# A change to a kernel

A Trainium2 kernel in Tile. Each change is traced through the code before it is run; then its result is given, and at the end why.

## The inputs

From the reference program:

~~~python
D_MODEL = 1024
BATCH = 1
SEQ = 1024
DEPTH = 2
DEEPNORM_ALPHA = (2 * DEPTH) ** 0.25
DEEPNORM_BETA = (8 * DEPTH) ** -0.25
LN_EPS = 1e-5
N_EVEN = (DEPTH + 1) // 2
N_ODD = DEPTH // 2
GDN_HEADS = D_MODEL // 256
GDN_KDIM = 128
GDN_VDIM = 128
GDN_W = GDN_HEADS * GDN_VDIM
CONV_K = 4
GDN_CHUNK = 64
S5_W = D_MODEL // 2
S5_GROUP_CH = 16
S5_GROUPS = S5_W // S5_GROUP_CH
S5_STATE = 64
MIX_W = GDN_W + S5_W
IN_AB = 4 * GDN_W + 2 * GDN_HEADS + S5_W
ATTN_HEAD_DIM = 64
ATTN_HEADS = D_MODEL // ATTN_HEAD_DIM
DILATED_CONFIGS = ((128, 1), (512, 4), (2048, 16))
MOE_GROUPS = 4
EXPERTS_PER_GROUP = 8
N_EXPERTS = MOE_GROUPS * EXPERTS_PER_GROUP
EXPERT_FF = D_MODEL // 2
MOE_TOP_K = 2
MOE_BLOCK = 128
kernel_name = "hybrid_gdn_s5_dilated_hmoe_trunk"
~~~

The reference program's inputs, by name, type and shape:

~~~text
x: float32 [1, 1024, 1024]
w_in_ab: float32 [1, 1024, 2568]
conv_qkv: float32 [1, 4, 1536]
gdn_a_log: float32 [1, 4]
gdn_dt_bias: float32 [1, 4]
gdn_norm: float32 [1, 128]
s5_lam_re: float32 [1, 32, 64]
s5_lam_im: float32 [1, 32, 64]
s5_log_dt: float32 [1, 32]
s5_b_re: float32 [1, 32, 64, 16]
s5_b_im: float32 [1, 32, 64, 16]
s5_c_re: float32 [1, 32, 16, 64]
s5_c_im: float32 [1, 32, 16, 64]
s5_d: float32 [1, 512]
s5_w_glu: float32 [1, 512, 512]
w_out_ab: float32 [1, 1024, 1024]
w_qkv_c: float32 [1, 1024, 3072]
w_out_c: float32 [1, 1024, 1024]
ln_mix_g: float32 [2, 1024]
ln_mix_b: float32 [2, 1024]
router_group_w: float32 [2, 1024, 4]
router_group_b: float32 [2, 4]
router_expert_w: float32 [2, 1024, 32]
router_expert_b: float32 [2, 32]
moe_w_gate: float32 [2, 32, 1024, 512]
moe_w_up: float32 [2, 32, 1024, 512]
moe_w_down: float32 [2, 32, 512, 1024]
ln_ffn_g: float32 [2, 1024]
ln_ffn_b: float32 [2, 1024]
~~~

## The kernel

This version passes the check below. Parts that the changes do not touch are left out, as marked.

~~~python
import math
from contextlib import nullcontext
import numpy as np
import concourse.bass as bass
import concourse.tile as tile
from concourse import mybir
from concourse.bass import ds
F32 = mybir.dt.float32
F32R = mybir.dt.float32r
BF16 = mybir.dt.bfloat16
I32 = mybir.dt.int32
AF = mybir.ActivationFunctionType
OP = mybir.AluOpType
# ... lines 14 to 18 left out
KT = 8
NE = 32
# ... lines 21 to 28 left out
BLOCKS = 24
# ... lines 30 to 34 left out
LAT = {"k": 6.9, "norm": 6.96, "dec": 9.17, "lt": 2, "x": 31.32, "t0": 0.9, "a": 0.96, "p": 1.6, "o": 0.43, "kb": 6.9,
       "nw": 0.81, "vn": 0.47, "sq": 1.2, "s": 0.65, "u": 6, "sx": 8.84, "sy": 3.6, "sw": 2}
# ... lines 37 to 44 left out
def _layout():
    j = np.arange(128)[:, None]
    i = np.arange(128)[None, :]
    f = {
        "ident": j == i,
# ... lines 50 to 74 left out
    shared = ("ident", "ones", "pref4", "pref32", "eidx", "tokv", "ridx", "pidx", "half", "keyb")
# ... lines 76 to 97 left out
    }
WAIT = object()
MM = 0.22
def weave(trunk, *streams):
    now, ready = 0.0, {s: 0.0 for s in streams}
    ahead, gate = [], None
    info = mybir.DependencyInfo(mybir.DependencyClass.NoSync, mybir.DependencyReason.DATA)
    while ready:
        for s in [s for s in ready if ready[s] <= now]:
            trunk.last = None
            v = next(s, None)
            if v is None:
                del ready[s]
                break
            if v is not WAIT:
                if trunk.last is not None:
                    if s is not streams[-1]:
                        ahead.append((now, trunk.last))
                    else:
                        while ahead and ahead[0][0] < now - SLACK:
                            gate = ahead.pop(0)[1]
                        if gate is not None:
                            trunk.tc.add_manual_dep(trunk.last, gate.name, info, reason="fills a gap")
                now += v[0]
                ready[s] = now + v[1]
                break
        else:
            now = min(ready[s] for s in ready if ready[s] > now)
class Trunk:
    def __init__(self, tc, I, out):
        self.tc, self.nc, self.I, self.out = tc, tc.nc, I, out
        self.cf = [None, None]
    def pool(self, name, bufs=1, psum=False, side=None):
        kw = {"space": PSUM} if psum else {}
        if side:
            kw["side"] = side
        return self.tc.tile_pool(name=name, bufs=bufs, reuse_waits="tile", **kw)
    def dram(self, name, shape, dt=F32):
        return self.nc.dram_tensor(name, shape, dt, kind="Internal").ap()
    def mm(self, *args, **kw):
        self.last = self.nc.tensor.matmul(*args, **kw).ins
    def tr(self, *args):
        self.last = self.nc.tensor.transpose(*args).ins
    def bank(self, name, tag):
        return self.ps.tile([128, 512], F32, name=name, tag=tag, bufs=self.banks[tag])
    def consts(self, i, p):
        self.cf[i] = p.tile([128, CF_AT["all"][i]], F32, name=f"cf{i}")
        self.nc.sync.dma_start(self.cf[i], self.I[f"cf{i}"])
    def c(self, k):
        i, o, n = CF_AT[k]
        return self.cf[i][:, o:o + n]
    def bcast_rows(self, tl, src, n):
        return self.nc.sync.dma_start(tl, bass.AP(tensor=src.tensor, offset=src.offset, ap=[[0, 128], [1, n]]))
    def row_stats(self, wk, r):
        nc = self.nc
        st = wk.tile([128, 2, 6], F32, name="ln_st", tag="ln_st", bufs=3)
        for a in range(2):
            nc.vector.bn_stats(st[:, a], r[:, a * 512:(a + 1) * 512])
        mv = wk.tile([128, 9], F32, name="ln_mv", tag="ln_mv", bufs=3)
        nc.vector.bn_aggr(mv[:, 0:2], st.rearrange("p a b -> p (a b)"))
        nc.vector.tensor_scalar(mv[:, 2:3], mv[:, 1:2], LN_EPS, None, op0=OP.add)
        nc.vector.tensor_scalar(mv[:, 8:9], mv[:, 0:1], -1.0, None, op0=OP.mult)
        self.rsqrt(mv[:, 2:3], mv[:, 3:8])
        return mv
    def rsqrt(self, v, w):
        self.nc.scalar.activation(w[:, 0:1], v, AF.Sqrt)
        self.newton(v, w)
    def newton(self, v, w):
        nc = self.nc
        s, r, q, n, o = (w[:, i:i + 1] for i in range(5))
        nc.vector.reciprocal(r, s)
        nc.vector.scalar_tensor_tensor(q, r, v, r, op0=OP.mult, op1=OP.mult)
        nc.vector.tensor_scalar(n, q, -0.5, 1.5, op0=OP.mult, op1=OP.add)
        nc.vector.tensor_mul(o, r, n)
    def layer_norm(self, r, mv, g, b):
        nc = self.nc
        last = nc.scalar.activation(r, r, AF.Identity, bias=mv[:, 8:9])
        nc.vector.scalar_tensor_tensor(r, r, mv[:, 7:8], g, op0=OP.mult, op1=OP.mult)
        return last, nc.vector.tensor_tensor(r, r, b, op=OP.add)
    def router_weights(self, l, wk, wp, ps):
# ... lines 178 to 183 stand in the diff
        rb = wp.tile([128, 36], F32, name="orb", bufs=1)
        self.bcast_rows(rb, self.I["rb"][l], 36)
        sw = wp.tile([128, 2, 36], F32, name="osw", bufs=1)
        for i, w in ((1, wb), (0, wr)):
            nc.vector.tensor_tensor(w, wr, gb[:, i, :, None].to_broadcast([128, KT, 36]), op=OP.mult)
            nc.vector.tensor_reduce(sw[:, i], w.rearrange("p k n -> p n k"), axis=AX.X, op=OP.add)
        p = ps.tile([128, 512], F32, name="lgW", tag="m")
        nc.tensor.matmul(p[:, :72], self.ones, sw.rearrange("p i n -> p (i n)"), start=True, stop=True)
# ... lines 192 to 204 stand in the diff
    def route(self, t0, t1, R, lg, first, wk, ps):
        nc = self.nc
        n = t1 - t0
        ts = slice(t0, t1)
        i = [0]
        if t0 == 0:
            R["pt"] = ps.tile([128, 512], F32, name="ptab", tag="ptab", bufs=1)
        def T(shape, dt=F32):
            i[0] += 1
            return wk.tile([128, 4, *shape], dt, name=f"rt{i[0]}", tag=f"rt{i[0]}", bufs=1)[:, :n]
        def bc(ap, w):
            return ap[:, :, None].to_broadcast([128, n, w])
        def top(src, m, pref, out, op):
            w = src.shape[2]
            nc.vector.tensor_reduce(m, src, axis=AX.X, op=OP.max)
            eq, mx = T([w]), T([])
            if n == 1:
                nc.vector.scalar_tensor_tensor(eq[:, 0], src[:, 0], m, self.c(pref), op0=OP.is_equal, op1=OP.mult)
            else:
                nc.vector.tensor_tensor(eq, src, bc(m, w), op=OP.is_equal)
                nc.vector.tensor_tensor(eq, eq, self.c(pref)[:, None, :].to_broadcast([128, n, w]), op=OP.mult)
            nc.vector.tensor_reduce(mx, eq, axis=AX.X, op=OP.max)
            nc.vector.tensor_tensor(out, eq, bc(mx, w), op=op)
        M = [R["M"][:, k, ts] for k in range(2)]
        others, el = T([4]), T([NE])
        top(lg[:, ts, 0:4], R["max"][:, 0, ts], "pref4", others, OP.not_equal)
        nc.vector.scalar_tensor_tensor(
            el.rearrange("p t (g e) -> p t g e", g=4), others[:, :, :, None].to_broadcast([128, n, 4, 8]), -1e30,
            lg[:, ts, 4:36].rearrange("p t (g e) -> p t g e", g=4), op0=OP.mult, op1=OP.add)
        top(el, R["max"][:, 1, ts], "pref32", M[0], OP.is_equal)
        nc.vector.scalar_tensor_tensor(el, M[0], -3e38, el, op0=OP.mult, op1=OP.add)
        top(el, R["max"][:, 2, ts], "pref32", M[1], OP.is_equal)
        Mb = T([NE], BF16)
        nc.vector.tensor_tensor(Mb, M[0], M[1], op=OP.add)
        pr = ps.tile([128, 512], F32, name="rank", tag="rank", bufs=1)
        terms = [(0, self.triu, Mb)]
        if t0:
            terms.append((0, self.onesb, R["acc"][:, None, :].to_broadcast([128, n, NE])))
        for j in range(n - 1):
            terms.append((j + 1, self.onesb, Mb[:, j:j + 1].to_broadcast([128, n - 1 - j, NE])))
        for q, (j, w, x) in enumerate(terms):
            nc.tensor.matmul(pr[:, j * NE:n * NE], w, x, start=(q == 0), stop=(q == len(terms) - 1))
        vals = T([2, 2, NE], BF16)
        tokv = self.c("tokv").rearrange("p (a t k) -> p a t k", a=2, k=2)
        for k in range(2):
            for part in range(2):
                nc.vector.tensor_tensor(vals[:, :, k, part], M[k],
                                        tokv[:, part, ts, k:k + 1].to_broadcast([128, n, NE]), op=OP.mult)
        rank = pr[:, :n * NE].rearrange("p (t e) -> p t e", e=NE)
        for k in range(2):
            pk = T([NE])
            rk = R["rk"][:, k, ts]
            if n == 1:
                nc.vector.tensor_tensor_reduce(out=pk[:, 0], in0=rank[:, 0], in1=M[k][:, 0], scale=1.0, scalar=0.0,
                                               op0=OP.mult, op1=OP.add, accum_out=rk)
            else:
                nc.vector.tensor_tensor(pk, rank, M[k], op=OP.mult)
                nc.vector.tensor_reduce(rk, pk, axis=AX.X, op=OP.add)
# ... lines 263 to 269 stand in the diff
                                     stop=(t1 == NT and k + part == 2))
        if t1 < NT:
            a = wk.tile([128, NE], BF16, name="acc", tag=f"acc{t0}", bufs=1)
            acc = T([NE])[:, 0]
            nc.vector.tensor_reduce(acc, Mb.rearrange("p t e -> p e t"), axis=AX.X, op=OP.add)
            if t0:
                nc.vector.tensor_tensor(a, acc, R["acc"], op=OP.add)
            else:
                nc.vector.tensor_copy(a, acc)
            R["acc"] = a
            return
        assert n == 1
        cnt = pr[:, 256:256 + NE]
        nc.tensor.matmul(cnt, self.onesb, R["acc"], start=True, stop=False)
        nc.tensor.matmul(cnt, self.onesb, Mb[:, 0], start=False, stop=True)
        none = T([NE])[:, 0]
        nc.vector.tensor_scalar(none, cnt, self.c("pidx"), float(BIG), op0=OP.is_le, op1=OP.mult)
        fx = slice(0, FIXED)
        nc.vector.tensor_tensor(first[:, 0, fx], pt[:, fx], none[:, fx], op=OP.add)
        R["end"] = nc.vector.tensor_scalar(first[:, 1, fx], first[:, 0, fx], 1, None, op0=OP.logical_shift_right)
        nc.vector.tensor_tensor(R["tab"], pt, none, op=OP.add)
        nc.vector.tensor_copy(R["cnt"], cnt)
    def sort(self, ov, first, small, order, wk, ps):
        nc = self.nc
        w = wk.tile([NE, 256], F32, name="osort", tag="ovw", bufs=1)
        key, hot, tmp, tab = w[:, 0:32], w[:, 32:64], w[:, 64:96], w[:, 128:256]
        kp, rank = w[:, 96:97], w[:, 97:98]
        ident = self.ident[:NE, :NE]
        nc.vector.scalar_tensor_tensor(key, ov[:NE, 0], float(NE), self.c("keyb")[:NE], op0=OP.mult, op1=OP.add)
        nc.vector.tensor_tensor(tmp, key, ident, op=OP.mult)
        nc.vector.tensor_reduce(kp, tmp, axis=AX.X, op=OP.add)
        nc.vector.tensor_scalar(tmp, key, kp, None, op0=OP.is_gt)
        nc.vector.tensor_reduce(rank, tmp, axis=AX.X, op=OP.add)
        nc.vector.tensor_scalar(hot, self.c("ridx")[:NE, :NE], rank, None, op0=OP.is_equal)
        p = ps.tile([128, 512], F32, name="soP", tag="m")
        nc.tensor.transpose(p[:NE, :128], ov[:, 2], self.ident)
        nc.vector.tensor_copy(tab, p[:NE, :128])
        p = ps.tile([128, 512], F32, name="soQ", tag="m")
        nc.tensor.matmul(p[0:1, 64:96], self.c("pidx")[:NE], hot, start=True, stop=True)
        nc.tensor.matmul(p[:, 96:128], rank.to_broadcast([NE, 128]), ident, start=True, stop=True)
        nc.tensor.matmul(p[:, 0:NE], tab, hot, start=True, stop=True)
        for a in range(2):
            nc.tensor.matmul(p[64 * a:64 * a + 64, NE:2 * NE], tab[:, 0:64], hot, start=True, stop=True)
        nc.vector.tensor_copy(order, p[0:1, 64:96])
        nc.vector.tensor_copy(ov[:, 1], p[:, 96:128])
        lg = slice(FIXED, LARGE)
        nc.vector.tensor_copy(first[:, 0, lg], p[:, lg])
        nc.vector.tensor_scalar(first[:, 1, lg], first[:, 0, lg], 1, None, op0=OP.logical_shift_right)
        d = p[:, NE + LARGE:2 * NE]
        h = SMALL // 2
        for a in range(2):
            r = slice(64 * a, 64 * a + 64)
            nc.vector.tensor_copy(small[r, SMALL:], d[r, a * h:a * h + h])
        nc.vector.tensor_scalar(small[:, SMALL:], small[:, SMALL:], 1, None, op0=OP.logical_shift_right)
        nc.vector.tensor_scalar(small[:, :SMALL], d, 2.0, self.c("half")[:, 0:1], op0=OP.mult, op1=OP.add)
    def gates(self, R, lg, gate, place, wk):
        nc = self.nc
        def T(name, shape):
            return wk.tile([128, NT, *shape], F32, name=name, bufs=1)
        mg, m1, m2 = (R["max"][:, i] for i in range(3))
        sh, pg, e2, den = T("gsh", [4]), T("gpg", []), T("ge2", []), T("gden", [])
        nc.vector.tensor_tensor(sh, lg[:, :, 0:4], mg[:, :, None].to_broadcast([128, NT, 4]), op=OP.subtract)
        nc.scalar.activation(sh, sh, AF.Exp)
        nc.vector.tensor_reduce(pg, sh, axis=AX.X, op=OP.add)
        nc.vector.reciprocal(pg, pg)
        nc.vector.tensor_sub(e2, m2, m1)
        nc.scalar.activation(e2, e2, AF.Exp)
        nc.vector.tensor_scalar(den, e2, 1.0, None, op0=OP.add)
        nc.vector.reciprocal(den, den)
        nc.vector.tensor_mul(gate[:, :, 0], pg, den)
        nc.vector.tensor_mul(gate[:, :, 1], gate[:, :, 0], e2)
        ef = T("gef", [])
        for k in range(2):
            M = R["M"][:, k]
            nc.vector.tensor_tensor(M, M, self.c("eidx")[:, None, :].to_broadcast([128, NT, NE]), op=OP.mult)
            nc.vector.tensor_reduce(ef, M, axis=AX.X, op=OP.add)
            nc.vector.scalar_tensor_tensor(ef, R["rk"][:, k], float(NE), ef, op0=OP.mult, op1=OP.add)
            nc.vector.tensor_copy(place[:, :, k], ef)
    def table(self, l, place):
        nc = self.nc
# ... lines 350 to 367 left out
    def split(self, src, hi, lo, eng=None):
        nc = self.nc
        nc.scalar.activation(hi, src, AF.Copy)
# ... lines 371 to 388 left out
    def weights(self, src):
# ... lines 390 to 395 left out
        W = []
        for c in range(2):
# ... lines 398 to 402 left out
            with after(nc.scalar):
                self.last_hi = nc.scalar.activation(hi, r[:, h], AF.Copy)
# ... lines 405 to 412 left out
    def transposed(self, xg, a, ps):
        px = ps.tile([128, 512], F32, name="px", tag="m")
        for k in range(4):
            self.nc.tensor.transpose(px[:, k * 128:(k + 1) * 128], xg[:, (4 * a + k) * 128:(4 * a + k + 1) * 128],
                                     self.ident)
        return px.rearrange("p (k t) -> p k t", k=4)
    def large(self, hd, yd, xg, gi, si, wsrc, wk, ps, before=False, behind=False):
# ... lines 420 to 429 left out
        W = []
# ... lines 431 to 447 left out
        for f in range(4):
            nc.tensor.transpose(ph[:, f * 128:(f + 1) * 128], hdn[:, f * 128:(f + 1) * 128], self.ident)
        hh = wk.tile([128, 4, 128], F32R, name="hh", tag="hh", bufs=1)
        hl = wk.tile([128, 4, 128], F32R, name="hl", tag="hl", bufs=1)
        W = self.weights(wsrc(4)) if behind else []
# ... lines 453 to 465 left out
        nc.scalar.activation(ot[:, 0:512], po[0], AF.Copy)
# ... lines 467 to 470 left out
    def small(self, hd, yd, xg, gi, si, wsrc, X, held, wk, ps):
        nc = self.nc
        if not X:
            self.gather(hd, xg, gi)
            x = wk.tile([128, KT, 2, 64], F32, name="xs", tag="xh")
            for a in range(2):
# ... lines 477 to 480 left out
                else:
                    nc.scalar.activation(o, px, AF.Copy)
# ... lines 483 to 489 left out
        W = [self.raw_weights(wsrc(q)) for q in range(6)] if held == 1 else []
# ... lines 491 to 506 left out
        for f in range(2):
            nc.tensor.transpose(ph[:, f * 128:(f + 1) * 128], hdn[:, f * 128:(f + 1) * 128], self.ident)
        hs = wk.tile([128, 2, 2, 64], F32, name="hs", tag="hh", bufs=1)
        nc.vector.tensor_copy(hs.rearrange("p f a t -> p (f a t)"), ph[:, 0:256])
        W = W[4:]
# ... lines 512 to 522 left out
        if held is not None:
            E = self.held["E"]
            a, v = self.ends[held]
            with self.tc.issue_after(a.ins) if a else nullcontext():
                nc.scalar.activation(E[held][sides[0]], po[sides[0]], AF.Copy)
# ... lines 528 to 532 left out
        with self.tc.issue_after(self.last_hi.ins):
            nc.scalar.activation(ot, po, AF.Copy)
# ... lines 535 to 541 left out
        wk.tile([128, D], F32, name="ot", tag="ot", bufs=1)
# ... lines 543 to 659 left out
    def overflow(self, ov, over, wk, ps):
# ... lines 661 to 664 left out
        cnt, rank = ov[:BLOCKS, 0], ov[:BLOCKS, 1]
        idx = self.c("pidx")[:BLOCKS]
        nc.vector.tensor_scalar(cap, rank, float(LARGE) - 0.5, None, op0=OP.is_lt)
# ... lines 668 to 685 left out
        for i in range(2):
            nc.tensor.matmul(p[0:1, i * BLOCKS:(i + 1) * BLOCKS], f[:, i:i + 1], self.ident[:BLOCKS, :BLOCKS],
# ... lines 688 to 693 left out
    def row_tile(self, t, hd, a, scale):
        ld = self.nc.sync.dma_start(a, hd[t * 128:(t + 1) * 128, :])
        if scale:
            self.last_a = self.nc.scalar.activation(a, a, AF.Copy, scale=ALPHA)
# ... lines 698 to 708 left out
    def combine(self, l, hd, yd, gate, rows, hot, diag, wk, ps, nx, done):
# ... lines 710 to 730 left out
        def rest(t):
            ST[t] = wk.tile([128, 10], F32, name="fst", tag="fst", bufs=3)
            if t >= H and not l:
                nc.scalar.activation(A[t], A[t], AF.Copy, scale=ALPHA)
                self.gated(t, A[t], Y[t], gate, ST[t])
        def norm(t):
            a, st, y = A[t], ST[t], Y[t]
            if l:
# ... lines 739 to 741 left out
                for h in halves:
                    if pe:
                        nc.tensor.matmul(p[:, h], self.ident if t < H else al, a[:, h], start=True, stop=False)
# ... lines 745 to 751 left out
                if pe:
                    nc.scalar.activation(a, p, AF.Copy, accum_out=st[:, 0:1])
# ... lines 754 to 763 left out
            if l and t < PEH:
                nc.scalar.activation(st[:, 1:2], st[:, 0:1], AF.Copy, scale=-1.0 / D)
# ... lines 766 to 814 left out
    def next_x(self, t, o, h1d, xTh, xTl, ps):
# ... lines 816 to 818 left out
        for q in range(2):
            pt = ps.tile([128, 512], F32, name="ct", tag="ct", bufs=3)
            for k in range(4):
                kk = 4 * q + k
                nc.tensor.transpose(pt[:, k * 128:(k + 1) * 128], o[:, kk * 128:(kk + 1) * 128], self.ident)
            self.split(pt.rearrange("p (k t) -> p k t", k=4), xTh[:, 4 * q:4 * q + 4, ts],
                       xTl[:, 4 * q:4 * q + 4, ts])
    def out_weights(self, k, raw, wp, eng=None):
        hi = wp.tile([128, D], F32R, name=f"ohi{k}")
        lo = wp.tile([128, D], F32R, name=f"olo{k}")
# ... lines 829 to 839 left out
    def out_stage(self, l, ytd, W, last, po, first_ps, xd, hd, gate, first, place, ov, rp, wk, wp,
                  part):
        nc = self.nc
        g = wp.tile([128, D], F32, name="og", bufs=1)
        b = wp.tile([128, D], F32, name="ob", bufs=1)
        lg = rp.tile([128, NT, 36], F32, name="lg")
        ps = None
# ... lines 847 to 849 left out
        for t in range(NT):
# ... lines 851 to 878 left out
            if t == 0:
                wr = self.router_weights(l, wk, wp, ps)
            mv = self.row_stats(wk, r)
            rT = wk.tile([128, KT, 128], F32, name="orT", tag="orT", bufs=1)
            for q in range(2):
                pt = ps.tile([128, 512], F32, name="opt", tag="m")
                for k in range(4):
                    kk = 4 * q + k
                    nc.tensor.transpose(pt[:, k * 128:(k + 1) * 128], r[:, kk * 128:(kk + 1) * 128], self.ident)
                nc.scalar.activation(rT[:, 4 * q:4 * q + 4], pt.rearrange("p (k t) -> p k t", k=4), AF.Copy)
            self.logits(t, rT, mv, wr, lg, wk, ps)
# ... lines 890 to 897 left out
    def project_weights(self, src, wp):
        nc = self.nc
        W = []
        for q in range(2):
            r = wp.tile([128, 512], F32, name="praw", tag="praw")
            nc.sync.dma_start(r, src[:, q * 512:(q + 1) * 512])
            hi = wp.tile([128, 512], F32R, name="phi", tag="phi")
            lo = wp.tile([128, 512], F32R, name="plo", tag="plo")
# ... lines 906 to 925 left out
    def value_parts(self, V, vp, a):
# ... lines 927 to 930 left out
        for c in range(2):
            self.last_a = nc.scalar.activation(hi[:, c], r[:, c], AF.Copy)
            self.last_v = nc.vector.tensor_tensor(lo[:, c], r[:, c], hi[:, c].bitcast(F32), op=OP.subtract)
        return hi, lo
    def values(self, t, W, xTh, xTl, V, ps):
# ... lines 936 to 943 left out
        def out():
            nc.scalar.activation(V[:, t, 0:512], p[0], AF.Copy)
            nc.vector.tensor_copy(V[:, t, 512:1024], p[1])
        return out
    def attention(self, xTh, xTl, xp, V, ytd, ps, wp):
        nc = self.nc
        self.banks = {"pj": 2}
        ps.tile([128, D], F32, name="s", tag="s")
        am = wp.tile([128, 1024], F32, name="amask", bufs=1)
# ... lines 953 to 956 left out
        with self.pool("at", 2) as ap, self.tc.manual_schedule(engines={mybir.EngineType.PE}):
# ... lines 958 to 979 left out
            def transposed(u):
# ... lines 981 to 983 left out
                for j0 in range(0, i + 1, 4):
                    j1 = min(j0 + 4, i + 1)
                    pp = ps.tile([128, 512], F32, name="pp", tag="pp", bufs=2)
                    for j in range(j0, j1):
                        nc.tensor.transpose(pp[:, (j - j0) * 128:(j - j0 + 1) * 128],
                                            sm[:, j * 128:(j + 1) * 128], self.ident)
                    v = pp[:, :(j1 - j0) * 128].rearrange("p (j q) -> p j q", q=128)
                    if j0 == 0:
                        nc.scalar.activation(pt[:, j0:j1], v, AF.Copy)
# ... lines 993 to 997 left out
            def out(u):
# ... lines 999 to 1010 left out
                nc.scalar.activation(yts[pr][:, ts], po[:, :128], AF.Copy)
# ... lines 1012 to 1014 left out
            def fillers():
                yield from self.qk(pairs, xTh, xTl, ap, wp)
# ... lines 1017 to 1056 left out
    def qk(self, pairs, xTh, xTl, ap, wp):
        nc = self.nc
        lo_half, hi_half = slice(0, 64), slice(64, 128)
        def load(n, q):
            r = wp.tile([128, 256], F32, name="praw", tag="praw")
            nc.sync.dma_start(r, self.I["wqk"][n // 2, n % 2][:, q * 256:(q + 1) * 256])
            hi = wp.tile([128, 256], F32R, name="phi", tag="phi", bufs=4)
            lo = wp.tile([128, 256], F32R, name="plo", tag="plo", bufs=4)
            nc.scalar.activation(hi, r, AF.Copy)
            nc.gpsimd.tensor_tensor(lo, r, hi.bitcast(F32), op=OP.subtract)
            return hi, lo
        W = [load(0, q) for q in range(4)]
        for n in range(16):
# ... lines 1070 to 1073 left out
            for c in range(2):
# ... lines 1075 to 1088 left out
                for a, (h, g) in enumerate(((lo_half, hi_half), (hi_half, lo_half))):
                    if n % 2 == 0:
                        nc.scalar.activation(QS[a][h, cs], p[h], AF.Copy, scale=0.125)
# ... lines 1092 to 1094 left out
                    for o in (h, g):
                        nc.scalar.activation(KH[a][o, cs], p[h], AF.Copy)
# ... lines 1097 to 1101 left out
    def gdn_gates(self, xTh, xTl, wk, gk):
# ... lines 1103 to 1112 left out
        for a in range(2):
# ... lines 1114 to 1119 left out
            nc.scalar.activation(baT[:, h], p[:16], AF.Copy)
        p2 = self.bank("ba_t", "m")
        for c in range(8):
            self.tr(p2[:, c * 16:(c + 1) * 16], baT[:, c * 128:(c + 1) * 128], self.ident[:16, :16])
# ... lines 1124 to 1176 left out
    def gdn_project(self, i, W, xTh, xTl, wk, out):
# ... lines 1178 to 1180 left out
        def conv(a, p):
            acc = wk.tile([128, 512], F32, name="acc", tag="acc")
            nc.scalar.activation(acc, p, AF.Copy, scale=cw[:, 3:4])
# ... lines 1184 to 1195 left out
    def gdn_in(self, h, H, gk):
# ... lines 1197 to 1231 left out
        for c0, cs in halves:
# ... lines 1233 to 1243 left out
            for c in range(4):
                self.tr(pb[:, c * 128:(c + 1) * 128],
                                    bnk[:, c0 + c:c0 + c + 1].to_broadcast([128, 128]), self.ident)
# ... lines 1247 to 1277 left out
    def gdn_inverse(self, H, gk):
# ... lines 1279 to 1290 left out
        for c0, cs in halves:
            p = M("t0")
            for c in range(4):
                self.tr(p[:, c * 128:(c + 1) * 128], TT[:, c0 + c], self.ident)
            nc.scalar.activation(tt[:, cs], v4(p), AF.Copy)
# ... lines 1296 to 1328 left out
    def gdn_out(self, h, H, ytd, gk, done, gated):
# ... lines 1330 to 1341 left out
        for c0, cs in halves:
            pk = M("pk")
            for c in range(4):
                self.tr(pk[:, c * 128:(c + 1) * 128], kq[:, c0 + c, 0:128], self.ident)
# ... lines 1346 to 1348 left out
            for c in range(4):
                self.tr(pv[:, c * 128:(c + 1) * 128], vT[:, (c0 + c) * 128:(c0 + c + 1) * 128], self.ident)
# ... lines 1351 to 1354 left out
        for c0, cs in halves:
# ... lines 1356 to 1358 left out
            nc.scalar.activation(nw[:, cs], v4(pw), AF.Copy)
# ... lines 1360 to 1362 left out
        for c in range(8):
# ... lines 1364 to 1383 left out
            nc.scalar.activation(oT[:, c], po[:, :128], AF.Copy)
# ... lines 1385 to 1388 left out
        for c0, cs in halves:
            pn = M("opn")
            self.mm(pn, self.c("mean"), sq[:, cs].rearrange("p c i -> p (c i)"), start=True, stop=False)
            for c in range(4):
                self.mm(pn[:, c * 128:(c + 1) * 128], ssq[:, c0 + c:c0 + c + 1].to_broadcast([128, 128]),
                                 self.ident, start=False, stop=(c == 3))
# ... lines 1395 to 1442 left out
        mul, sub, add = nc.vector.tensor_mul, nc.vector.tensor_sub, nc.vector.tensor_add
# ... lines 1444 to 1530 left out
    def s5_u(self, u, W, xTh, xTl, udr, wk):
        nc = self.nc
        def put(a, p):
            uP = wk.tile([128, 8, 64], F32, name="uP", tag="acc")
            nc.scalar.activation(uP, p.rearrange("p (c r) -> p r c", r=8), AF.Copy)
# ... lines 1536 to 1547 left out
    def s5_pair(self, g0, u, y, toep, bk):
# ... lines 1549 to 1567 left out
        t, W = T("t"), T("W")
        gtt(lay(W), rev(self.P[0]), bc(self.BA), op=OP.mult)
        gtt(lay(t), rev(self.P[1]), bc(self.BB), op=OP.mult)
        gtt(W, W, t, op=OP.add)
        ps = self.bank("s5w", "s")
        for g in range(2):
            self.tr(ps[:, g * 128:(g + 1) * 128], W[:, g], self.ident)
# ... lines 1575 to 1577 left out
        nc.scalar.activation(W1, pw, AF.Copy)
        nc.scalar.activation(W2[:, :, 0:64], pw[:, :, 64:128], AF.Copy)
        nc.scalar.activation(W2[:, :, 64:128], pw[:, :, 0:64], AF.Copy, scale=-1.0)
# ... lines 1581 to 1620 left out
        py = self.bank("s5y", "s")
# ... lines 1622 to 1626 left out
        nc.scalar.activation(y, v2(py), AF.Copy)
        yield 1.3, LAT['sw']
# ... lines 1629 to 1663 left out
    def mixer0(self, ytd, p):
        nc = self.nc
        udr, ydr = self.dram("udr", [512, 8, 128]), self.dram("ydr", [512, 8, 128])
        def pool(name, bufs=1, **kw):
# ... lines 1668 to 1670 left out
        self.ps = pool("ps0", space=PSUM)
# ... lines 1672 to 1681 left out
        wp = pool("wp", 2)
        wk = pool("wk", 2)
# ... lines 1684 to 1689 left out
        W0 = self.project_weights(win[4], wp)
# ... lines 1691 to 1742 left out
        def project(op, h):
# ... lines 1744 to 1752 left out
            W = W0 if i == 4 else self.project_weights(win[i], wp)
            yield from self.gdn_project(i, W, xTh, xTl, wk, lambda a: t[:, 4 * a:4 * a + 4, o:o + 128])
        def fill():
            left = FILL.split()
            while left:
# ... lines 1758 to 1767 left out
                if op == "U":
                    yield from self.s5_u(n, self.project_weights(win[16 + n], wp), xTh, xTl, udr, wk)
# ... lines 1770 to 1772 left out
            for q in (wk, wp, xp):
# ... lines 1774 to 1842 left out
    def run(self):
        nc, I = self.nc, self.I
        with self.pool("c") as p:
            self.consts(0, p)
            self.ident, self.ones = self.c("ident"), self.c("ones")
# ... lines 1848 to 1862 left out
            for l in range(2):
# ... lines 1864 to 1866 left out
                else:
                    self.ps = alloc("aps", 2, space=PSUM)
                    with self.pool("awp", 2) as wp:
                        *out, op = self.attention(xTh, xTl, xp, V, ytd, self.ps, wp)
# ... lines 1871 to 1882 left out
                with self.pool(f"ow{l}", 2) as wk, self.pool(f"owp{l}") as wp:
                    self.out_stage(l, ytd, *out, xd, hd, gate, first, place, ov, pools[-1], wk, wp,
# ... lines 1885 to 1888 left out
                with self.pool(f"mx{l}", side="right") as xp, self.pool(f"rawb{l}", RAWB, side="right") as rawb, \
# ... lines 1890 to 1906 left out
                    def tail():
# ... lines 1908 to 1916 left out
                        else:
# ... lines 1918 to 1920 left out
                            nc.vector.tensor_scalar(al, self.ident, ALPHA, None, op0=OP.mult)
                            dg = vp.tile([128, NT - H, 2, 128], F32, name="cdg")
                            for u in range(H, NT):
                                for k in range(2):
                                    nc.vector.tensor_scalar(dg[:, u - H, k], self.ident, gate[:, u, k:k + 1], None,
# ... lines 1926 to 1947 left out
                with self.pool(f"cw{l}", 2, side="right") as wk, self.pool(f"cps{l}", psum=True) as ps:
# ... lines 1949 to 1954 left out
                    nc.scalar.activation(wk.tile([128, 1], F32, name="warm", bufs=1), self.ident[:, 0:1], AF.Sqrt)
# ... lines 1956 to 1963 left out
def layouts(d):
# ... lines 1965 to 1974 left out
    o = {
# ... lines 1976 to 1993 left out
        "wr": np.stack([_pack(np.concatenate([d["router_group_w"][l], d["router_expert_w"][l]], 1)).reshape(128, 8, 36)
                        for l in range(2)]),
        "rb": np.concatenate([d["router_group_b"], d["router_expert_b"]], 1),
# ... lines 1997 to 2017 left out
~~~

## The check

Each version is built for the chip and then run in the instruction-level simulator with its race detector on. The run must end, and the outputs must be finite and agree with the reference within bounds. A version can fail by a data race, a semaphore race, a deadlock, NaN or inf, wrong values, a read of memory that it has not written, or a refusal by the build. The simulator fills memory that was never written with NaN and refuses most reads of bytes that still belong to an earlier tile. Tile gives a tile its slot at its first write; tiles of one tag take their slots in the order in which the code first writes them, while other ready work may be reordered; a deadlock over slots is found when the kernel is built. The race detector takes semaphore waits and drains, with what follows from them, as order. Queue order serves between TensorE's matmuls and transposes, except in the row-tile case below; on another engine it does not order a compute instruction's write after an earlier compute instruction's read, whatever the distance. It also counts as data races, when nothing orders them, two engines on one PSUM bank and 32-partition quadrant, reads included; two matmuls from different row tiles of one tiling mode into one bank and quadrant; and two Pool instructions in which different Q7 cores both read or both write the same 16 partitions, the cores being counted from each operand's start partition. A wait on an engine's compute instruction covers its earlier compute instructions. Most reads of SBUF or PSUM bytes last written under another tensor's name are refused, padding included.

## Change 1, to the kernel above

~~~diff
--- before.py
+++ after.py
@@ -178,6 +178,10 @@
         nc = self.nc
         wr = wp.tile([128, KT, 36], F32, name="owr", bufs=1)
         nc.sync.dma_start(wr, self.I["wr"][l])
+        both = wp.tile([128, 36], F32, name="olb", bufs=1)
+        nc.vector.tensor_tensor(both, self.ident[:, 0:36], self.ident[:, 64:100], op=OP.add)
+        h = wp.tile([128, 128], F32, name="olh", bufs=1)
+        nc.vector.memset(h, 0.0)
         wb = wk.tile([128, KT, 128], F32, name="owb", tag="orT", bufs=1)[:, :, :36]
         gb = wp.tile([128, 2, KT], F32, name="ogb", bufs=1)
         nc.sync.dma_start(gb, self.I["lnm"][l])
@@ -192,13 +196,18 @@
         nc.vector.tensor_tensor(rb, rb, p[:, 36:72], op=OP.add)
         sw = sw[:, 0]
         nc.vector.tensor_copy(sw, p[:, :36])
-        return wr, sw, rb
+        return wr, both, h, sw, rb
     def logits(self, t, rT, mv, W, lg, wk, ps):
         nc = self.nc
-        wr, sw, rb = W
+        wr, both, h, sw, rb = W
         p = ps.tile([128, 512], F32, name="lgP", tag="m")
         for k in range(KT):
-            nc.tensor.matmul(p[:, :36], rT[:, k, :], wr[:, k, :], start=(k == 0), stop=(k == KT - 1))
+            a = k % 2 * 64
+            nc.tensor.matmul(p[a:a + 36, 128:256], wr[:, k, :], rT[:, k, :], start=(k < 2), stop=(k >= KT - 2))
+        nc.scalar.activation(h[0:36], p[0:36, 128:256], AF.Copy)
+        nc.vector.tensor_copy(h[64:100], p[64:100, 128:256])
+        p = ps.tile([128, 512], F32, name="lgQ", tag="rank", bufs=1)
+        nc.tensor.matmul(p[:, :36], h, both, start=True, stop=True)
         d = wk.tile([128, 36], F32, name="lgd", tag="lgd")
         nc.vector.scalar_tensor_tensor(d, sw, mv[:, 8:9], p[:, :36], op0=OP.mult, op1=OP.add)
         nc.vector.scalar_tensor_tensor(lg[:, t, :], d, mv[:, 7:8], rb, op0=OP.mult, op1=OP.add)
@@ -263,7 +272,7 @@
         pt = R["pt"][:, :NE]
         for t in range(n):
             for k in range(2):
-                oh = wk.tile([128, 128], BF16, name="oh", tag="oh", bufs=4)
+                oh = wk.tile([128, 128], BF16, name="oh", tag="oh", bufs=3)
                 nc.vector.tensor_scalar(oh, self.c("ridx"), R["rk"][:, k, t0 + t:t0 + t + 1], None, op0=OP.is_equal)
                 for part in range(2):
                     nc.tensor.matmul(pt, oh, vals[:, t, k, part], start=(t0 + t + k + part == 0),
~~~

### Trace

1. The hunks, in order.
- Hunk 1 (`router_weights`): adds `both` ("olb", [128, 36] fp32) and `h` ("olh", [128, 128] fp32) in pool `wp`, one buffer each; a VectorE add of two `ident` slices and a VectorE memset.
- Hunk 2, return value: `both` and `h` are passed to `logits`.
- Hunk 2, `logits`: the matmuls into `lgP` (tag "m") swap operands and write `p[a:a + 36, 128:256]`, with a = 0 or 64; `start=(k < 2)`, `stop=(k >= KT - 2)`. A ScalarE copy and a VectorE copy move the two parts into `h`. A new PSUM tile `lgQ` (tag "rank", bufs=1) takes one matmul of `h` with `both`.
- Hunk 3 (`route`): tag "oh" goes from 4 buffers to 3.

2. Contents of `both`. `ident` is `j == i` over 128 × 128. `both[p, n] = ident[p, n] + ident[p, 64 + n]`, which is 1 at p = n and at p = 64 + n for n in 0..35, and 0 elsewhere. Both inputs are SBUF fp32 and start at partition 0, so the rule on two inputs in different quadrants is not touched. All 128 × 36 elements are written under the name "olb" before any read.

3. Contents of `h`. `nc.vector.memset(h, 0.0)` writes all 128 × 128 elements once, at `t == 0`. Each tile then rewrites partitions 0..35 and 64..99. Partitions 36..63 and 100..127 keep 0, so the fold matmul reads no NaN fill. The two tiles cost 144 + 512 bytes per partition plus padding; growth is small.

4. The matmul loop by hand. `wr[:, k, :]` is [128, 36] and is now the stationary operand; `rT[:, k, :]` is [128, 128] and moves. The output is [36, 128]: logits by token.
- k = 0: a = 0, partitions 0..35, start true.
- k = 1: a = 64, partitions 64..99, start true.
- k = 2: a = 0, start false. k = 3: a = 64, start false.
- k = 6: a = 0, stop true. k = 7: a = 64, stop true.
Columns 128..255 are bytes 512..1023 of one 2 KiB bank. Both outputs start at a legal column tile position, 0 and 64.

5. Does the start at k = 1 clear the written-bits of the group opened at k = 0? The Trainium skill, page "PSUM — Partial Sum Buffer", gives the zero region as the whole bank times the quadrants that the matmul writes. With M = 36 that is two quadrants from the first partition: 0 and 1 for a = 0, 2 and 3 for a = 64. The regions are disjoint, so k = 2, 4, 6 accumulate on k = 0 and k = 3, 5, 7 on k = 1. The sums are sound.

6. Do the eight matmuls race among themselves? All read 128 partitions from partition 0, so they share one row tile and differ only in column tile. The check accepts queue order between TensorE instructions of one row tile. Closed by the operands `wr[:, k, :], rT[:, k, :]`.

7. The two evacuations, `nc.scalar.activation(h[0:36], p[0:36, 128:256], AF.Copy)` and `nc.vector.tensor_copy(h[64:100], p[64:100, 128:256])`. Question: two engines on one bank and quadrant? ScalarE reads quadrants 0 and 1; VectorE reads quadrants 2 and 3. No quadrant is shared, so the pair is no conflict even when it overlaps in time. Against TensorE: the ScalarE read needs k = 6, and k = 7 writes only partitions 64..99, outside quadrants 0 and 1. The VectorE read needs k = 7, the last writer of the tile. Both copies are traced through Tile, which draws the waits on these tile accesses. Each reads exactly the partitions and columns that the matmuls wrote: 0..35 and 64..99, columns 128..255. Input and output start on the same partition in each copy, and the writes into `h` are disjoint.

8. Reuse of `h` over tiles. At tile t + 1 the copies overwrite what the fold matmul of tile t read as its stationary operand. This is a write after read across engines on one tile with one name, and Tile orders it with a semaphore. The first copies follow the memset on the same tile as a tracked write after write. The effect is serialisation only.

9. The fold. `nc.tensor.matmul(p[:, :36], h, both, start=True, stop=True)` gives `out[tok, n] = h[n, tok] + h[64 + n, tok]`, the sum of even and odd k, which equals the old `rT.T @ wr`. Shape [128, 36], K = 128, both operands fp32 in SBUF. Multiplying by 1 and 0 in fp32 changes only the rounding order. The next line reads `p[:, :36]` of the rebound `p`, which is `lgQ`, and those columns are fully written.

10. Tag "rank" now has two users with one slot. `lgQ` is declared [128, 512] fp32 with bufs=1, as is `pr` in `route`, so no bank is added if both come from the same pool. The call of `route` lies in lines left out, so the pool it receives and its place in the loop cannot be confirmed. Within the printed code, `lgQ` of tile t is written by one matmul and read by one VectorE instruction inside `logits`, then is free. `pr` is a local of `route`; `rank` and `cnt` are views read only inside that call, and `R["cnt"]` is a copy. `route(t0, t1)` reads `lg[:, ts]`, so it is written after `logits(t1 - 1)`. The order of first writes is then `lgQ` up to t1 − 1, `pr`, `lgQ` of t1. Does any reader of `pr` need a later `lgQ`? Its readers need `M` and, through `pr`, `R["acc"]`, both from tiles below t1. No cycle over the slot appears. A read of the earlier tile's bytes does not occur either, since `pr[:, :n * NE]` is written by the first term with start true, and `cnt` by its own two matmuls.

11. Tag "oh" with 3 buffers. Each `oh` is written by one VectorE instruction and read by two matmuls (part 0 and 1) in the same trip. Trips 0, 1, 2 take three slots; trip 3 waits for the matmuls of trip 0, which need only `oh` of trip 0, `vals` and `pt`. The last trip (t = n − 1, k = 1) behaves alike. At most one tile must be live, so 3 suffices.

12. Weighing. No printed line yields a fault: accumulation groups are disjoint by quadrant, every byte read is written first, and the slot orders are acyclic. The riskiest new access is the pair of evacuations by two engines from one bank, closed by the partition ranges `p[0:36, 128:256]` and `p[64:100, 128:256]`. The remaining doubt is the unseen pool of tag "rank" and the builder's handling of a 36-column fp32 output at partition 64. The forecast is a pass.

Verdict before the run: it passes the check (chance of passing: 82 in 100).

### Result

The version passed the check.

## Why change 1 passed

A near version read memory that it had not written, or went out of bounds:

~~~text
RuntimeError: Attempt to read data for sbuf tensor lgh_5356 (id: 800) accessed memory that's potentially conflicting with
  - lgh_5250 (line 205, 
~~~

From that version to this one:

~~~diff
--- before.py
+++ after.py
@@ -181,4 +181,6 @@
         both = wp.tile([128, 36], F32, name="olb", bufs=1)
         nc.vector.tensor_tensor(both, self.ident[:, 0:36], self.ident[:, 64:100], op=OP.add)
+        h = wp.tile([128, 128], F32, name="olh", bufs=1)
+        nc.vector.memset(h, 0.0)
         wb = wk.tile([128, KT, 128], F32, name="owb", tag="orT", bufs=1)[:, :, :36]
         gb = wp.tile([128, 2, KT], F32, name="ogb", bufs=1)
@@ -195,15 +197,12 @@
         sw = sw[:, 0]
         nc.vector.tensor_copy(sw, p[:, :36])
-        return wr, both, sw, rb
+        return wr, both, h, sw, rb
     def logits(self, t, rT, mv, W, lg, wk, ps):
         nc = self.nc
-        wr, both, sw, rb = W
+        wr, both, h, sw, rb = W
         p = ps.tile([128, 512], F32, name="lgP", tag="m")
         for k in range(KT):
             a = k % 2 * 64
             nc.tensor.matmul(p[a:a + 36, 128:256], wr[:, k, :], rT[:, k, :], start=(k < 2), stop=(k >= KT - 2))
-        h = wk.tile([128, 128], F32, name="lgh", tag="lgh", bufs=1)
-        if t == 0:
-            nc.vector.memset(h, 0.0)
         nc.scalar.activation(h[0:36], p[0:36, 128:256], AF.Copy)
         nc.vector.tensor_copy(h[64:100], p[64:100, 128:256])
~~~

The likeliest break was the fold `nc.tensor.matmul(p[:, :36], h, both, start=True, stop=True)`. It reads all 128 partitions of `h`, while each trip of `logits` writes only `h[0:36]` and `h[64:100]`, 72 partitions. The other 56, partitions 36..63 and 100..127, rely on one memset.

The deciding rule comes from the check: most reads of SBUF or PSUM bytes last written under another tensor's name are refused, padding included. The passing version allocates `h = wp.tile([128, 128], F32, name="olh", bufs=1)` once in `router_weights`, clears it with `nc.vector.memset(h, 0.0)`, and passes that same tensor to every trip, so the zeros stay under the name that reads them.

The near version called `wk.tile(..., name="lgh", tag="lgh", bufs=1)` inside `logits`, making a new tensor per trip in one slot, and cleared it only `if t == 0`. From t = 1 on, the 56 partitions still belonged to the earlier tile. The message fits: a read of `lgh_5356` conflicts with `lgh_5250`, likely the fold at t = 1 reading the zeros of t = 0; the instruction is not named.

The other risks close by partition range: the two accumulation groups and the two copies use quadrants 0, 1 against 2, 3, which the Trainium skill, page "PSUM — Partial Sum Buffer", treats as independent. No chip run is shown.

The trace in hindsight. Step 3 decided it: one memset of all 128 × 128 elements on the single tile "olh", with partitions 36..63 and 100..127 kept at 0; step 8 added that it is one tile with one name. Step 3 framed the danger as NaN fill; the near version shows it as a refused read of an earlier tile's bytes. No step's argument is found false, but step 12 calls the output at partition 64 "36-column": `p[64:100, 128:256]` has 36 partitions and 128 columns, as step 4 says. Step 10 rested on left-out lines, the call of `route` and its pool. The pass settles, for the build and simulator, both open doubts: `lgQ` with tag "rank" fits without a slot deadlock, and the 36-partition fp32 output at partition 64 is accepted.

To carry over. Where a matmul reads a buffer whose padding is zeroed once and only part is rewritten per trip, check that the `tile()` call and the memset run together, once, and that every trip uses that same tensor. A `tile()` call per trip makes a new tensor, and a memset under `if t == 0` covers only the first one.
